# Input stage: RMS statistic moved from GpSimd to Vector reductions, rope tables deferred, and first projection units spread over four PSUM banks

A Trainium2 kernel in raw Bass, reviewed for correctness before it was run.

## The reference

~~~python
import jax, jax.numpy as jnp
from jax import lax
import numpy as np
D_MODEL = 2048
BATCH = 1
SEQ = 512
DEPTH = 1
D_PLE = 256
RMS_EPS = 1e-6
POOL_WINDOWS = (2, 4, 8, 16)
N_POOL_GROUPS = 4
POOL_GROUP_DIM = 128
D_POOL = N_POOL_GROUPS * POOL_GROUP_DIM
N_HEADS = 12
QK_NOPE_DIM = 128
QK_ROPE_DIM = 64
QK_HEAD_DIM = QK_NOPE_DIM + QK_ROPE_DIM
V_HEAD_DIM = 128
Q_LORA_RANK = 512
KV_LORA_RANK = 512
D_ATTN = N_HEADS * V_HEAD_DIM
ROPE_THETA = 10000.0
Q_BLOCK = 128
D_MIX = D_POOL + D_ATTN
D_IN = D_POOL + Q_LORA_RANK + KV_LORA_RANK + QK_ROPE_DIM
PEER_HEADS = 8
PEER_N_KEYS = 128
PEER_N_EXPERTS = PEER_N_KEYS * PEER_N_KEYS
PEER_TOPK = 16
PEER_HALF_DIM = 128
PEER_QUERY_DIM = 2 * PEER_HALF_DIM
PEER_TOKEN_CHUNK = 128
PEER_V_SCALE = 0.5
kernel_name = "hymba_pool_mla_peer_block"
def rmsnorm(x, g):
    xf = x.astype(jnp.float32)
    y = xf * lax.rsqrt(jnp.mean(xf * xf, axis=-1, keepdims=True) + RMS_EPS)
    return (y * g.astype(jnp.float32)).astype(x.dtype)
def rope_tables(positions):
    inv_freq = ROPE_THETA ** (-jnp.arange(0, QK_ROPE_DIM, 2, dtype=jnp.float32) / QK_ROPE_DIM)
    ang = positions.astype(jnp.float32)[..., None] * inv_freq
    return jnp.cos(ang), jnp.sin(ang)
def apply_rope(x, cos, sin):
    half = x.shape[-1] // 2
    x1, x2 = x[..., :half], x[..., half:]
    c = cos.astype(x.dtype)
    s = sin.astype(x.dtype)
    return jnp.concatenate([x1 * c - x2 * s, x2 * c + x1 * s], axis=-1)
def pool_mixer(xp, pool_w, pool_scale):
    b, s, _ = xp.shape
    xg = xp.astype(jnp.float32).reshape(b, s, N_POOL_GROUPS, POOL_GROUP_DIM)
    csum = jnp.cumsum(xg, axis=1)
    t = jnp.arange(s)
    outs = []
    for gi, w in enumerate(POOL_WINDOWS):
        c = csum[:, :, gi]
        lag = jnp.pad(c[:, :s - w], ((0, 0), (w, 0), (0, 0)))
        cnt = jnp.minimum(t + 1, w).astype(jnp.float32)[None, :, None]
        outs.append((c - lag) / cnt - xg[:, :, gi])
    pooled = jnp.stack(outs, axis=2).astype(xp.dtype)
    mixed = jnp.einsum('bsgc,gcd->bsgd', pooled, pool_w).reshape(b, s, D_POOL)
    return mixed * pool_scale
def mla_attention(q_c, kv_c, k_r, q_norm_g, w_uq, kv_norm_g, w_ukv, cos, sin):
    b, s, _ = q_c.shape
    q = (rmsnorm(q_c, q_norm_g) @ w_uq).reshape(b, s, N_HEADS, QK_HEAD_DIM)
    q_nope = q[..., :QK_NOPE_DIM]
    q_rope = apply_rope(q[..., QK_NOPE_DIM:], cos[:, :, None], sin[:, :, None])
    kv = (rmsnorm(kv_c, kv_norm_g) @ w_ukv).reshape(b, s, N_HEADS, QK_NOPE_DIM + V_HEAD_DIM)
    k_nope = kv[..., :QK_NOPE_DIM]
    v = kv[..., QK_NOPE_DIM:]
    k_rope = apply_rope(k_r, cos, sin)
    scale = QK_HEAD_DIM ** -0.5
    outs = []
    for qb in range(s // Q_BLOCK):
        q0 = qb * Q_BLOCK
        kend = q0 + Q_BLOCK
        sc = (jnp.einsum('bqhd,bkhd->bhqk', q_nope[:, q0:kend], k_nope[:, :kend])
              + jnp.einsum('bqhr,bkr->bhqk', q_rope[:, q0:kend], k_rope[:, :kend]))
        sc = sc.astype(jnp.float32) * scale
        causal = jnp.arange(kend)[None, :] <= (q0 + jnp.arange(Q_BLOCK))[:, None]
        sc = jnp.where(causal, sc, jnp.float32(-1e30))
        pr = jax.nn.softmax(sc, axis=-1).astype(v.dtype)
        outs.append(jnp.einsum('bhqk,bkhd->bqhd', pr, v[:, :kend]))
    o = jnp.concatenate(outs, axis=1)
    return o.reshape(b, s, D_ATTN)
def peer_ffn(xn, wq, sub_keys, u, v):
    b, s, d = xn.shape
    t = b * s
    xt = xn.reshape(t, d)
    q = (xt @ wq).reshape(t, PEER_HEADS, 2, PEER_HALF_DIM)
    sc = jnp.einsum('thpc,hpnc->thpn', q, sub_keys).astype(jnp.float32)
    top_v, top_i = lax.top_k(sc, PEER_TOPK)
    kk = PEER_TOPK * PEER_TOPK
    cand_v = (top_v[:, :, 0, :, None] + top_v[:, :, 1, None, :]).reshape(t, PEER_HEADS, kk)
    cand_id = (top_i[:, :, 0, :, None] * PEER_N_KEYS + top_i[:, :, 1, None, :]).reshape(t, PEER_HEADS, kk)
    best_v, best_pos = lax.top_k(cand_v, PEER_TOPK)
    expert = jnp.take_along_axis(cand_id, best_pos, axis=-1)
    gate = jax.nn.softmax(best_v, axis=-1).astype(xn.dtype)
    n_chunks = t // PEER_TOKEN_CHUNK
    def chunk_fn(args):
        xc, ec, gc = args
        hc = jnp.einsum('cd,chkd->chk', xc, u[ec])
        ac = gc * jax.nn.gelu(hc)
        return jnp.einsum('chk,chkd->cd', ac, v[ec])
    out = lax.map(chunk_fn, (
        xt.reshape(n_chunks, PEER_TOKEN_CHUNK, d),
        expert.reshape(n_chunks, PEER_TOKEN_CHUNK, PEER_HEADS, PEER_TOPK),
        gate.reshape(n_chunks, PEER_TOKEN_CHUNK, PEER_HEADS, PEER_TOPK)))
    return out.reshape(b, s, d)
def setup_inputs(seed: int = 0) -> dict:
    key = jax.random.key(seed)
    ks = jax.random.split(key, 24)
    f32 = jnp.float32
    nrm = lambda k, shape, sc: jax.random.normal(k, shape, f32) * sc
    gain = lambda k, shape: 1.0 + 0.02 * jax.random.normal(k, shape, f32)
    L = DEPTH
    return {
        "x": jax.random.normal(ks[0], (BATCH, SEQ, D_MODEL), f32),
        "p": jax.random.normal(ks[1], (DEPTH, BATCH, SEQ, D_PLE), f32),
        "positions": jnp.broadcast_to(jnp.arange(SEQ, dtype=jnp.int32), (BATCH, SEQ)),
        "mix_norm_g": gain(ks[2], (L, D_MODEL)),
        "w_in": nrm(ks[3], (L, D_MODEL, D_IN), D_MODEL ** -0.5),
        "pool_w": nrm(ks[4], (L, N_POOL_GROUPS, POOL_GROUP_DIM, POOL_GROUP_DIM), POOL_GROUP_DIM ** -0.5),
        "pool_scale": gain(ks[5], (L, D_POOL)),
        "q_norm_g": gain(ks[6], (L, Q_LORA_RANK)),
        "w_uq": nrm(ks[7], (L, Q_LORA_RANK, N_HEADS * QK_HEAD_DIM), Q_LORA_RANK ** -0.5),
        "kv_norm_g": gain(ks[8], (L, KV_LORA_RANK)),
        "w_ukv": nrm(ks[9], (L, KV_LORA_RANK, N_HEADS * (QK_NOPE_DIM + V_HEAD_DIM)), KV_LORA_RANK ** -0.5),
        "w_o": nrm(ks[10], (L, D_MIX, D_MODEL), D_MIX ** -0.5),
        "ffn_norm_g": gain(ks[11], (L, D_MODEL)),
        "peer_wq": nrm(ks[12], (L, D_MODEL, PEER_HEADS * PEER_QUERY_DIM), D_MODEL ** -0.5),
        "peer_sub_keys": nrm(ks[13], (L, PEER_HEADS, 2, PEER_N_KEYS, PEER_HALF_DIM), PEER_HALF_DIM ** -0.5),
        "peer_u": nrm(ks[14], (L, PEER_N_EXPERTS, D_MODEL), D_MODEL ** -0.5),
        "peer_v": nrm(ks[15], (L, PEER_N_EXPERTS, D_MODEL), PEER_V_SCALE),
        "ple_norm_g": gain(ks[16], (L, D_MODEL)),
        "ple_w_gate": nrm(ks[17], (L, D_MODEL, D_MODEL), D_MODEL ** -0.5),
        "ple_w_proj": nrm(ks[18], (L, D_PLE, D_MODEL), D_PLE ** -0.5),
        "final_norm_g": gain(ks[19], (D_MODEL,)),
    }
def reference(x, p, positions, mix_norm_g, w_in, pool_w, pool_scale, q_norm_g, w_uq,
              kv_norm_g, w_ukv, w_o, ffn_norm_g, peer_wq, peer_sub_keys, peer_u, peer_v,
              ple_norm_g, ple_w_gate, ple_w_proj, final_norm_g):
    cos, sin = rope_tables(positions)
    h = x
    o1 = D_POOL
    o2 = o1 + Q_LORA_RANK
    o3 = o2 + KV_LORA_RANK
    for i in range(DEPTH):
        z = rmsnorm(h, mix_norm_g[i]) @ w_in[i]
        y_pool = pool_mixer(z[..., :o1], pool_w[i], pool_scale[i])
        y_attn = mla_attention(z[..., o1:o2], z[..., o2:o3], z[..., o3:],
                               q_norm_g[i], w_uq[i], kv_norm_g[i], w_ukv[i], cos, sin)
        h = h + jnp.concatenate([y_pool, y_attn], axis=-1) @ w_o[i]
        h = h + peer_ffn(rmsnorm(h, ffn_norm_g[i]), peer_wq[i], peer_sub_keys[i], peer_u[i], peer_v[i])
        gate = jax.nn.sigmoid(rmsnorm(h, ple_norm_g[i]) @ ple_w_gate[i])
        h = h + gate * (p[i] @ ple_w_proj[i])
    return rmsnorm(h, final_norm_g)
_drawn_inputs = setup_inputs
def setup_inputs(seed=0):
    import zlib
    import numpy as np
    out = dict(_drawn_inputs(seed))
    spreads = {}
    factors = {'pool_scale': 18.488,
     'q_norm_g': 5.738,
     'kv_norm_g': 4.477,
     'ple_norm_g': 64.0,
     'final_norm_g': 8.472,
     'ffn_norm_g': 5.907}
    for name, (base, spread) in spreads.items():
        noise = np.random.default_rng([zlib.crc32(name.encode()), seed]).standard_normal(out[name].shape)
        drawn = base * np.exp(spread * noise) if base else spread * noise
        out[name] = __import__('jax').numpy.asarray(drawn.astype(out[name].dtype))
    for name, factor in factors.items():
        out[name] = (out[name] * factor).astype(out[name].dtype)
    return out
~~~

## The kernel before

This version passed the check below.

Parts that the change does not touch are left out, as marked.

~~~python
from contextlib import ExitStack
import concourse.bass as bass
import numpy as np
from concourse import mybir
F32 = mybir.dt.float32
F32R = mybir.dt.float32r
BF16 = mybir.dt.bfloat16
U32 = mybir.dt.uint32
I32 = mybir.dt.int32
ALU = mybir.AluOpType
ACT = mybir.ActivationFunctionType
AX = mybir.AxisListType
P = 128
T = 512
D = 2048
DC = D // P
TC = T // P
EPS = 1e-6
HEADS = 12
LC = 512 // P
QK = 192
SCALE = QK ** -0.5
WINDOWS = (2, 4, 8, 16)
PH = 8
TOPK = 16
NK = 128
HK = PH * TOPK
TD = 384
TCD = TD // P
D_PLE = 256
U_IN = 0
N_IN = 13
U_HEAD0 = U_IN + N_IN
HEAD_HALF = 6
U_V = U_HEAD0 + 1
N_V = HEADS // 4
U_HEAD = U_V + N_V - 1
U_WO = U_HEAD + HEADS
U_WQ = U_WO + DC
GROUP = 4
N_GROUPS = NK // GROUP
U_ALONE = U_WQ + 2 * PH + 2 * (PH - 1)
ALONE = 11
U_BLOCK = U_ALONE + ALONE
U_PEER = U_WQ + 2 * PH + N_GROUPS
PER_GROUP = 7
N_PEER = PER_GROUP * N_GROUPS
U_PROJ = U_PEER + N_PEER
U_GATE = U_PROJ + 2
C_IDENT, C_IOTA, C_MASK, C_DUP = 0, 128, 256, 384
C_GAIN = 512
G_MIX, G_FFN, G_PLE, G_FIN, G_Q, G_KV, G_POOL = (C_GAIN + o for o in (0, 16, 32, 48, 64, 68, 72))
N_GAIN = 76
TB = 32
N_TB = TD // TB
PUT_TB = P // TB
ONE_TB = N_TB - PUT_TB
OH = 8
ROWS = HK
EARLY = 16
PER_G = 8
G_DOT = (ROWS - EARLY) // PER_G
G_MIX = ROWS // PER_G
def build_block(nc, x_t, p_t, positions, gains, consts, rope_cols, pool_inv, w_in, pool_w, w_head, w_v,
                w_o, w_q, keys, u_t, u_rows, v, w_proj, w_gate, out_t):
    ctx = ExitStack()
    with ctx:
        base = (nc.sbuf_base + 63) // 64 * 64
        h_dram = nc.dram_tensor("spilled_scores", (N_GROUPS, P, TD), F32, kind="Internal").ap()
        g_dram = nc.dram_tensor("gate_matrix", (N_TB, P, NK, TB), F32, kind="Internal").ap()
        def at(name, offset, shape, dtype=F32):
            return nc.alloc_sbuf_tensor_at(name, shape, dtype, offset=base + offset)
        K = 1024
# ... lines 74 to 90 left out
        p_inv = at("p_inv", rest + 2 * K + 352, [P, 4, 16])
        neg_max = at("neg_max", rest + 2 * K + 640, [P, TC])
        row_sum = at("row_sum", rest + 2 * K + 672, [P, TC])
        row_inv = at("row_inv", rest + 2 * K + 704, [P, TC])
        rinv = at("rinv", rest + 3 * K, [P, T])
        table = at("table", rest + 5 * K, [P, T])
        acc = table
        x_rows = at("x_rows", rest + 7 * K, [P, D])
        zeros = x_rows
        expert = at("expert", rest + 15 * K, [P, PH, TOPK], U32)
        gate_rows = at("gate_rows", rest + 15 * K + 512, [P, ROWS])
        dots = at("dots", rest + 16 * K, [P, ROWS])
        mix = at("mix", rest + 16 * K + 512, [P, ROWS])
        ident_r = at("ident_r", rest + 17 * K, [P, P], F32R)
        rinv_col = at("rinv_col", rest + 17 * K + 512, [P, 2])
        z = at("z", h_at, [P, N_IN, T])
        win = [at(f"win{i}", h_at + (26 + 2 * i) * K, [P, T]) for i in range(2)]
        sq_x = at("sq_x", two, [P, DC, T])
        x_acc = at("x_acc", two + 32 * K, [P, T])
        pos_i = at("pos_i", two + 34 * K, [P, T], I32)
        ang = at("ang", two + 36 * K, [P, T])
        turn = at("turn", two + 38 * K, [P, T])
        mask_f = at("mask_f", two + 44 * K, [P, P])
        l_hi = [at(f"l_hi{i}", two + 16 * K * i, [P, LC, T], F32R) for i in range(2)]
        l_lo = [at(f"l_lo{i}", two + 16 * K * i + 8 * K, [P, LC, T], F32R) for i in range(2)]
        sq_l = at("sq_l", two + 32 * K, [P, LC, T])
        rinv_l = at("rinv_l", two + 42 * K, [P, T])
        q_n = at("q_n", two + 32 * K, [P, T])
        q_r = at("q_r", two + 34 * K, [P, T])
        k_n = at("k_n", two + 36 * K, [P, T])
        v_h = [at(f"v_h{i}", two + (38 + 2 * i) * K, [P, TC, P]) for i in range(2)]
        prob_t = at("prob_t", two + 42 * K, [P, TC, T])
        prob = at("prob", two + 50 * K, [P, TC * (TC + 1) // 2, P])
        key_p = at("key_p", two + 55 * K, [P, T])
        key_r = at("key_r", two + 57 * K, [P, T])
        pool_wt = at("pool_wt", two + 59 * K, [P, 4, P])
        dup = at("dup", two + 61 * K, [P, P])
        k_all = at("k_all", one, [P, 2 * PH, NK])
        q_f = [at(f"q_f{i}", one + (8 + 2 * i) * K, [P, T]) for i in range(2)]
        s_f = [at(f"s_f{i}", one + (12 + 2 * i) * K, [P, TC, NK]) for i in range(2)]
# ... lines 131 to 154 left out
        H = TD * 4
# ... lines 156 to 168 left out
        proj = at("proj", one, [P, DC, T])
        g_pre = at("g_pre", one + 56 * K, [P, T])
        g_sig = at("g_sig", one + 58 * K, [P, T])
        g_mul = at("g_mul", one + 60 * K, [P, T])
        bank = [ctx.enter_context(nc.psum_tensor(f"bank{i}", [P, T], F32)) for i in range(8)]
        def sem(name):
            return ctx.enter_context(nc.semaphore(name))
        raw_loaded = [sem(f"raw_loaded{s}") for s in range(2)]
        hi_ready = sem("hi_ready")
        lo_ready = sem("lo_ready")
        weights_used = sem("weights_used")
        const_in = sem("const_in")
        small_in = sem("small_in")
        x_in = [sem(f"x_in{i}") for i in range(4)]
        consts_done = sem("consts_done")
        x1_hi_ready = sem("x1_hi_ready")
        x1_ready = sem("x1_ready")
        sq_ready = sem("sq_ready")
        pool_step = sem("pool_step")
        win_step = sem("win_step")
        rope_step = sem("rope_step")
        rope_sin = sem("rope_sin")
        stat_sum, stat_var, stat_std, stat_inv = (sem(f"stat_{n}") for n in ("sum", "var", "std", "inv"))
        in_out = sem("in_out")
        lat_sq = sem("lat_sq")
        lat_norm = sem("lat_norm")
        lat_hi = sem("lat_hi")
        lat_ready = sem("lat_ready")
        key_turned = sem("key_turned")
        key_sum = sem("key_sum")
        key_ready = sem("key_ready")
        pooled = sem("pooled")
        pool_mixed = sem("pool_mixed")
        pool_hi = sem("pool_hi")
        x_again = sem("x_again")
        q_done, r_done = sem("q_done"), sem("r_done")
        act_proj = sem("act_proj")
# ... lines 206 to 263 left out
        PER_TOPK = 22
        ROPE_STEPS = 11
        ACC = DC + 1
        def a_slot(m, par):
            return m if m or not par else GROUP
        def head_block(j):
            return j if j < HEAD_HALF else j - HEAD_HALF + 8
        def chunk(tensor, n):
            if isinstance(n, int):
                return tensor[:, n, :]
# ... lines 274 to 290 left out
        def _(sp):
# ... lines 292 to 314 left out
            sp.dma_start(pool_wt[:, :, :], pool_w).then_inc(const_in, 16)
            sp.dma_start(pos_i[:, :], positions.to_broadcast([P, T])).then_inc(const_in, 16)
            with sp.Fori(1, N_IN) as n:
                load_unit(n, packed(w_in, n))
# ... lines 319 to 336 left out
            load_unit(U_WQ, packed(w_q, 0))
            sp.wait_ge(weights_used, U_WQ)
            sp.dma_start(k_all[:, :, :], keys).then_inc(keys_in, 16)
            load_unit(U_WQ + 1, packed(w_q, 1))
# ... lines 341 to 362 left out
            def load_g(g, par):
# ... lines 364 to 366 left out
                sp.dma_start(h_pre[par][:, :], h_dram[g]).then_inc(h_in[par], 16)
            def peer_group(g, par, first=False, last=False):
                if not first:
                    for m in range(1, GROUP - 1):
# ... lines 371 to 399 left out
        def _(pe):
# ... lines 401 to 404 left out
            def half_in(u, s):
                pe.wait_ge(lo_ready, 2 * u + 1 + s)
            def unit(u, slot, out, x_hi, x_lo, before=None, quarter_done=None):
                for b in range(16):
                    if b % 8 == 0:
# ... lines 410 to 412 left out
                    mm = passes(out, b, slot, x_hi(b), x_lo(b), b == 0, b == 15)
                    if b == 15:
                        mm.then_inc(weights_used, 1)
                    if quarter_done and b % 4 == 3:
                        quarter_done(b // 4)
            def all_x1(tensor):
                return lambda b: tensor[:, b, :]
            def all_x2(tensor):
                return lambda b: tensor[:, :, b, :]
            def dense_x2(tensor):
                return lambda b: tensor[:, 0:TCD, b, :]
            def unit_x1(u, slot, k, **more):
                unit(u, slot, bank[k][:, :], all_x1(x1_hi), all_x1(x1_lo), **more)
            def unit_x2(u, slot, k, **more):
                unit(u, slot, tokens(bank[k][:, :]), all_x2(x2_hi), all_x2(x2_lo), **more)
            def unit_dense(u, slot, k, **more):
                unit(u, slot, tokens(bank[k][:, 0:TD]), dense_x2(x2_hi), dense_x2(x2_lo), **more)
            def in_unit(u, slot):
                if not isinstance(u, int) or u >= 2:
                    pe.wait_ge(in_out, u - 1)
                unit_x1(u, slot, slot)
            unit_x1(0, 0, 0, before=lambda b: pe.wait_ge(x1_ready, b + 1))
            def x_sum(quarter):
                if quarter == 1:
                    pe.wait_ge(pool_step, DC - 1)
                    pe.matmul(bank[7][:, :], ones[:, :], x_acc[:, :], start=True, stop=True).then_inc(stat_sum, 1)
            unit_x1(1, 1, 1, quarter_done=x_sum)
            with pe.Fori(1, 3) as i:
                in_unit(2 * i, 0)
                in_unit(2 * i + 1, 1)
            def latent_sum(i):
                pe.wait_ge(lat_sq, i + 1)
                pe.wait_ge(stat_var, i + 1)
                for c in range(LC):
                    mm = pe.matmul(bank[7][:, :], ones[:, :], sq_l[:, c, :], start=(c == 0), stop=(c == LC - 1))
                mm.then_inc(stat_sum, 1)
            latent_sum(0)
            with pe.Fori(0, 2) as i:
                in_unit(2 * i + 6, 0)
                in_unit(2 * i + 7, 1)
            latent_sum(1)
            pe.wait_ge(key_turned, 1)
            pe.matmul(bank[6][:, :], dup[:, :], key_p[:, :], start=True, stop=True).then_inc(key_sum, 1)
            in_unit(10, 0)
            in_unit(11, 1)
            in_unit(12, 0)
            def project(part, u, slot, out, lat):
                for c in range(LC):
# ... lines 461 to 463 left out
                    mm = passes(out[:, :], blk, slot, l_hi[lat][:, c, :], l_lo[lat][:, c, :], c == 0, c == LC - 1)
                mm.then_inc((q_done, r_done, weights_used)[part], 1)
            def scores(hd):
                pe.wait_ge(act_proj, 2 * hd + 2)
# ... lines 468 to 476 left out
            def turn_probs(hd, t):
# ... lines 478 to 480 left out
                elif t >= 2:
                    pe.wait_ge(dve_turned if t == 2 else act_turned, 2 * hd + 1)
                out = bank[6 + t % 2]
                for c in range(t + 1):
# ... lines 485 to 508 left out
            pe.wait_ge(lat_ready, 2 * LC)
            pe.wait_ge(in_out, N_IN)
            project(0, U_HEAD0, U_HEAD0 % 2, bank[0], 0)
            project(1, U_HEAD0, U_HEAD0 % 2, bank[1], 0)
# ... lines 513 to 515 left out
            def values(n):
                slot = (U_V + n) % 2
                for t in range(TC):
# ... lines 519 to 524 left out
                    for c in range(LC):
# ... lines 526 to 531 left out
                        mm = pe.matmul(out, l_lo[1][:, c, ts], hi_c, start=False, stop=(c == LC - 1))
                    mm.then_inc(v_made if t < TC - 1 else weights_used, 1)
            for n in range(N_V - 1):
                values(n)
# ... lines 536 to 572 left out
            pe.wait_ge(acc_step, ACC)
            pe.matmul(bank[7][:, :], ones[:, :], acc[:, :], start=True, stop=True).then_inc(stat_sum, 1)
            unit_x2(U_WQ + 1, (U_WQ + 1) % 2, 1)
            pe.wait_ge(keys_in, 16)
# ... lines 577 to 610 left out
            pe.wait_ge(s_ready, 2 * PH - 1)
            pe.matmul(bank[2][:, 0:2], rinv[:, TD:T], ident[:, 0:2], start=True, stop=True).then_inc(col_made, 1)
            for e in range(1, 6):
                alone(e)
# ... lines 615 to 622 left out
            for e in range(6, ALONE):
                alone(e)
            def g_group(q, s, first=False):
                pe.wait_ge(oh_g, q + 1)
                for half in range(2):
# ... lines 628 to 654 left out
            def first_product(u, slot, b, scaled):
                if scaled is not None:
                    pe.wait_ge(e_scaled, scaled)
                unit_dense(u, slot, b)
            def second_product(g, par, q, u, slot, first=False):
                if q == 0:
                    pe.wait_ge(e_ready, GROUP * g + GROUP)
                half_in(u, 0)
                half_in(u, 1)
                for c in range(4):
                    if not (first and q == 0):
                        pe.wait_ge(v_added, 16 * g + 4 * q - 3 + c)
                    for m in range(GROUP):
                        a = a_slot(m, par)
                        mm = passes(bank[2 + c][:, 0:TD], 4 * m + c, slot, a_hi[a][:, :], a_lo[a][:, :],
                                    m == 0, m == GROUP - 1)
                    mm.then_inc(v_done if c < 3 else weights_used, 1)
            def peer_group(g, par, first=False, last=False, turn=False):
                for k, scaled in enumerate((g * GROUP, g * GROUP + 1, g * GROUP + 2)[:2 if last else 3]):
                    first_product(peer_unit(g, k), peer_slot(k, par), (1 + k + par) % 2,
# ... lines 675 to 691 left out
            for n in range(DC):
# ... lines 693 to 695 left out
                if n >= 4:
                    pe.wait_ge(dve_proj_out if n % 2 else act_proj_out, n // 2 - 1)
                elif n >= 2:
                    pe.wait_ge(v_added, 16 * N_GROUPS - 5 + n)
                for c in range(2):
                    mm = passes(bank[n % 4][:, :], b + c, u % 2, pt_hi[:, c, :], pt_lo[:, c, :], c == 0, c == 1)
                mm.then_inc(weights_used if n % 8 == 7 else proj_done, 1)
            pe.wait_ge(x3_ready, DC)
            pe.wait_ge(act_proj_out, DC // 2)
            pe.wait_ge(dve_proj_out, DC // 2)
            unit_x2(U_GATE, U_GATE % 2, 0)
            pe.wait_ge(acc_step, 2 * ACC)
            pe.matmul(bank[7][:, :], ones[:, :], acc[:, :], start=True, stop=True).then_inc(stat_sum, 1)
            unit_x2(U_GATE + 1, (U_GATE + 1) % 2, 1)
            with pe.Fori(1, DC // 2) as i:
# ... lines 711 to 713 left out
            pe.wait_ge(acc_step, 3 * ACC)
            pe.matmul(bank[7][:, :], ones[:, :], acc[:, :], start=True, stop=True).then_inc(stat_sum, 1)
        @block.scalar
        def _(act):
            def hi(u, slot, halves=(0, 1), n=8):
                for s in halves:
                    act.wait_ge(raw_loaded[s], 16 * u + 16)
                    if s == 0 and not (isinstance(u, int) and u < 2):
                        act.wait_ge(weights_used, u - 1)
                    act.activation(w_hi[slot][:, 8 * s:8 * s + n, :], raw[s][:, 0:n, :], ACT.Copy)\
                       .then_inc(hi_ready, 1)
            def alone():
                act.wait_ge(small_in, 16)
            def std(k, buf):
                act.wait_ge(stat_var, k + 1)
                act.activation(buf[:, :], buf[:, :], ACT.Sqrt).then_inc(stat_std, 1)
            act.wait_ge(small_in, 16)
            for i in range(4):
                if i < 2:
                    hi(0, 0, halves=(i,))
                act.wait_ge(x_in[i], 16)
                for c in range(4 * i, 4 * i + 4):
                    act.activation(x1_hi[:, c, :], h[:, c, :], ACT.Copy, scale=gain[:, c:c + 1])\
                       .then_inc(x1_hi_ready, 1)
                if i == 3:
                    hi(1, 1)
                for c in range(4 * i, 4 * i + 4):
                    act.activation(sq_x[:, c, :], h[:, c, :], ACT.Square).then_inc(sq_ready, 1)
            act.wait_ge(rope_step, ROPE_STEPS)
            act.activation(table[:, :], ang[:, :], ACT.Sin).then_inc(rope_sin, 1)
            std(0, rinv)
            with act.Fori(0, 2) as i:
                hi(2 * i + 2, 0)
                hi(2 * i + 3, 1)
            def latent_sq(i):
                act.wait_ge(in_out, 4 * i + 4)
                act.activation(sq_l[:, :, :], z[:, 4 * i:4 * i + 4, :], ACT.Square).then_inc(lat_sq, 1)
            def latent_hi(i):
                for c in range(LC):
                    act.wait_ge(lat_norm, 4 * i + c + 1)
                    act.activation(l_hi[i][:, c, :], z[:, 4 * i + c, :], ACT.Copy).then_inc(lat_hi, 1)
            hi(6, 0)
            latent_sq(0)
            std(1, rinv_l)
            latent_hi(0)
            with act.Fori(0, 2) as i:
                hi(2 * i + 7, 1)
                hi(2 * i + 8, 0)
            latent_sq(1)
            hi(11, 1)
            std(2, rinv_l)
            latent_hi(1)
# ... lines 766 to 772 left out
            def head_k(u):
                act.wait_ge(weights_used, u + 1)
                act.activation(k_n[:, :], bank[0][:, :], ACT.Copy).then_inc(act_proj, 1)
            def head_turned(hd, t):
# ... lines 777 to 818 left out
            def residual_out(n, k):
# ... lines 820 to 825 left out
                if not isinstance(n, int):
                    alone()
                    act.wait_ge(acc_step, n)
                act.activation(bank[2 + k][:, :], chunk(h, n), ACT.Square).then_inc(h_sq, 1)
            residual_out(0, 0)
            residual_out(1, 1)
# ... lines 832 to 841 left out
            def spill(n, k, u):
                if not isinstance(n, int) or n >= 1:
                    alone()
                    act.wait_ge(spill_stored, 16 * n)
                act.wait_ge(weights_used, u + 1)
                act.activation(h_out[:, :], bank[4 + k][:, 0:TD], ACT.Copy).then_inc(spill_out, 1)
                act.wait_ge(spill_out, n + 1)
# ... lines 849 to 887 left out
            def g_evict(b, s, q):
                for half in range(2):
                    act.wait_ge(g_done, 2 * ((TB // OH) * b + q) + half + 1)
                    t0 = OH * q + 4 * half
                    act.activation(g_blk[s][:, :, t0:t0 + 4].rearrange("p i t -> p t i"),
                                   bank[6 + half][:, :].rearrange("p (t i) -> p t i", i=NK), ACT.Copy)\
                       .then_inc(g_out, 1)
            def g_block(b, s, last=False):
                g_evict(b, s, 0)
                hi(b + U_BLOCK + 1, (U_BLOCK + 1 + s) % 2, halves=(0,))
# ... lines 898 to 921 left out
            def third_hi(c):
# ... lines 923 to 926 left out
                if c >= 2:
                    act.wait_ge(acc_step, ACC + c)
                act.activation(sq_h[c % 2][:, :], h[:, c, :], ACT.Square).then_inc(h3_sq, 1)
            def peer_group(g, par, first=False, last=False):
                p = g * GROUP + 1
                if first:
# ... lines 933 to 975 left out
            std(4, rinv)
            def gate_out(n, k, more=True):
                if more:
                    hi(n + U_GATE + 1, (U_GATE + 1 + k) % 2)
# ... lines 980 to 982 left out
                act.wait_ge(h_end, n + 1)
                act.activation(bank[2 + k][:, :], chunk(h, n), ACT.Square).then_inc(end_sq, 1)
            act.wait_ge(gate_pre, 1)
            act.activation(g_sig[:, :], g_pre[:, :], ACT.Sigmoid).then_inc(gate_sig, 1)
            act.wait_ge(h_end, 1)
            act.activation(bank[2][:, :], h[:, 0, :], ACT.Square).then_inc(end_sq, 1)
            with act.Fori(0, (DC - 2) // 2) as i:
                gate_out(2 * i + 1, 1)
# ... lines 991 to 994 left out
        def _(dve):
            def lo(u, slot, halves=(0, 1), n=8):
                for s in halves:
                    dve.wait_ge(hi_ready, 2 * u + s + 1)
                    dve.tensor_tensor(w_lo[slot][:, 8 * s:8 * s + n, :], raw[s][:, 0:n, :],
                                      w_hi[slot][:, 8 * s:8 * s + n, :].bitcast(F32), ALU.subtract)\
                       .then_inc(lo_ready, 1)
            def inverse(k, buf, n):
                dve.wait_ge(stat_sum, k + 1)
                dve.tensor_scalar(buf[:, :], bank[7][:, :], 1.0 / n, EPS, ALU.mult, ALU.add).then_inc(stat_var, 1)
                dve.wait_ge(stat_std, k + 1)
                dve.reciprocal(buf[:, :], buf[:, :]).then_inc(stat_inv, 1)
                dve.wait_ge(stat_inv, k + 1)
            dve.memset(ones[:, :], 1.0).then_inc(consts_done, 1)
            for c in range(DC):
                if c % 4 == 0 and c < 8:
                    lo(0, 0, halves=(c // 4,))
                dve.wait_ge(x1_hi_ready, c + 1)
                dve.scalar_tensor_tensor(x1_lo[:, c, :], h[:, c, :], gain[:, c:c + 1],
                                         x1_hi[:, c, :].bitcast(F32), ALU.mult, ALU.subtract).then_inc(x1_ready, 1)
            lo(1, 1)
            dve.wait_ge(const_in, 16 * 8)
            dve.tensor_copy(ident_b[:, :], ident[:, :]).then_inc(consts_done, 1)
            dve.tensor_copy(mask_b[:, :], mask_f[:, :]).then_inc(consts_done, 1)
            dve.tensor_copy(ident_r[:, :], ident[:, :]).then_inc(consts_done, 1)
            rope = [0]
            def rope_do(ins):
                rope[0] += 1
                ins.then_inc(rope_step, 1)
                dve.wait_ge(rope_step, rope[0])
            two_pi = 2 * np.pi
            c1 = 6.28125
            c2 = float(np.float32(round((two_pi - c1) * 2 ** 21) / 2 ** 21))
            c3 = float(np.float32(two_pi - c1 - c2))
            magic = 1.5 * 2 ** 23
            rope_do(dve.tensor_copy(ang[:, :], pos_i[:, :]))
            rope_do(dve.tensor_scalar(ang[:, :], ang[:, :], rope_c[:, 0:1], None, ALU.mult))
            rope_do(dve.tensor_scalar(turn[:, :], ang[:, :], 1 / two_pi, magic, ALU.mult, ALU.add))
            rope_do(dve.tensor_scalar(turn[:, :], turn[:, :], -magic, None, ALU.add))
            for c in (c1, c2, c3):
                rope_do(dve.scalar_tensor_tensor(ang[:, :], turn[:, :], -c, ang[:, :], ALU.mult, ALU.add))
            rope_do(dve.tensor_scalar(ang[:, :], ang[:, :], rope_c[:, 1:2], None, ALU.add))
            rope_do(dve.tensor_scalar(turn[:, :], ang[:, :], float(np.float32(np.pi)), -two_pi, ALU.is_gt, ALU.mult))
            rope_do(dve.tensor_tensor(ang[:, :], ang[:, :], turn[:, :], ALU.add))
            rope_do(dve.tensor_scalar(ang[:, :], ang[:, :], 3.1415925, -3.1415925, ALU.min, ALU.max))
            assert rope[0] == ROPE_STEPS
            inverse(0, rinv, D)
            def in_evict(u, slot):
                dve.wait_ge(weights_used, u + 1)
                dve.tensor_tensor(chunk(z, u), bank[slot][:, :], rinv[:, :], ALU.mult).then_inc(in_out, 1)
            def latent(i):
                inverse(i + 1, rinv_l, LC * P)
                for c in range(LC):
                    zc = z[:, 4 * i + c, :]
                    dve.scalar_tensor_tensor(zc, zc, gain[:, G_Q - C_GAIN + 4 * i + c:G_Q - C_GAIN + 4 * i + c + 1],
                                             rinv_l[:, :], ALU.mult, ALU.mult).then_inc(lat_norm, 1)
                for c in range(LC):
                    dve.wait_ge(lat_hi, 4 * i + c + 1)
                    dve.tensor_tensor(l_lo[i][:, c, :], z[:, 4 * i + c, :], l_hi[i][:, c, :].bitcast(F32),
                                      ALU.subtract).then_inc(lat_ready, 1)
            in_evict(0, 0)
            with dve.Fori(0, 2) as i:
                lo(2 * i + 2, 0)
                in_evict(2 * i + 1, 1)
                lo(2 * i + 3, 1)
                in_evict(2 * i + 2, 0)
            lo(6, 0)
            in_evict(5, 1)
            latent(0)
            with dve.Fori(0, 2) as i:
                lo(2 * i + 7, 1)
                in_evict(2 * i + 6, 0)
                lo(2 * i + 8, 0)
                in_evict(2 * i + 7, 1)
            dve.wait_ge(in_out, 9)
            dve.wait_ge(rope_sin, 1)
            dve.tensor_tensor(key_p[:, :], z[:, 8, :], table[:, :], ALU.mult).then_inc(key_turned, 1)
            lo(11, 1)
            latent(1)
            in_evict(10, 0)
            lo(12, 0)
            in_evict(11, 1)
            lo(U_HEAD0, U_HEAD0 % 2, n=HEAD_HALF)
            in_evict(12, 0)
# ... lines 1079 to 1082 left out
            def values_out(n):
                for t in range(TC):
                    if t < TC - 1:
                        dve.wait_ge(v_made, (TC - 1) * n + t + 1)
                    else:
                        dve.wait_ge(weights_used, U_V + n + 1)
                    dve.tensor_copy(v_all[:, 4 + 4 * n:8 + 4 * n, t * P:(t + 1) * P],
                                    bank[6 + t % 2][:, :].rearrange("p (h d) -> p h d", h=4)).then_inc(v_out, 1)
# ... lines 1091 to 1139 left out
            def acc_add(a, n, b, squares):
                dve.wait_ge(squares, n + 1)
                dve.wait_ge(acc_step, ACC * a + n + 1)
                dve.tensor_tensor(acc[:, :], acc[:, :], bank[b][:, :], ALU.add).then_inc(acc_step, 1)
            acc_clear()
            dve.wait_ge(x_again, 64)
            with dve.Fori(0, DC // 2) as i:
                for k in range(2):
                    n = 2 * i + k
                    lo(n + U_WO + 1, (U_WO + 1 + k) % 2)
                    dve.wait_ge(weights_used, n + U_WO + 1)
                    dve.tensor_tensor(chunk(h, n), bank[k][:, :], chunk(h, n), ALU.add).then_inc(h_ready, 1)
                    dve.wait_ge(x2_hi_ready, n + 1)
                    dve.scalar_tensor_tensor(chunk2(x2_lo, n), tokens(chunk(h, n)),
# ... lines 1154 to 1160 left out
            def step_by_step(done):
                k = [0]
                def step(ins, max_next=False):
                    k[0] += 1
                    ins.then_inc(topk_step, 1)
# ... lines 1166 to 1170 left out
            def query_out(n, k, u):
                dve.wait_ge(weights_used, u + 1)
                dve.tensor_tensor(q_f[k][:, :], bank[k][:, :], rinv[:, :], ALU.mult).then_inc(q_ready, 1)
            LOWEST = -3.0e38
            def top16(step, values, index, src, cut, n):
# ... lines 1176 to 1300 left out
            BLOCK_DOT = {1: 12, 2: 13, 4: 14, 5: 15}
# ... lines 1302 to 1313 left out
            def scale(j, m, par, n, u=None, b=None):
# ... lines 1315 to 1317 left out
                else:
                    dve.wait_ge(weights_used, u + 1)
                    scores = bank[b]
                dve.tensor_tensor(h_s[:, :], scores[:, 0:TD], rinv[:, 0:TD], ALU.mult).then_inc(e_scaled, 1)
            def gate(j, m, par, n):
                dve.wait_ge(e_gelu, j + 1)
# ... lines 1324 to 1334 left out
            def add_acc(i):
                dve.wait_ge(acc_turned, i + 1)
                hc = h[:, 4 * i:4 * i + 4, TD:T]
                dve.tensor_tensor(hc, tokens(bank[6 + i % 2][:, :]), hc, ALU.add).then_inc(acc_added, 1)
            def peer_group(g, g2, par, first=False, last=False, rows=lambda s: None, turn=False):
                p = g * GROUP + 1
                if first:
# ... lines 1342 to 1371 left out
                for q in range(4):
                    k = 3 + q - (1 if last else 0)
                    lo(peer_unit(g, k + 1), peer_slot(k + 1, par), halves=(0,))
                    for c in range(4):
                        if c < 3:
                            dve.wait_ge(v_done, 12 * g + 3 * q + c + 1)
                        else:
                            dve.wait_ge(weights_used, peer_unit(g, k) + 1)
                        hc = h[:, 4 * q + c, 0:TD]
                        dve.tensor_tensor(hc, bank[2 + c][:, 0:TD], hc, ALU.add).then_inc(v_added, 1)
                        if c == 0:
                            lo(peer_unit(g, k + 1), peer_slot(k + 1, par), halves=(1,))
# ... lines 1384 to 1420 left out
            for n in range(1, DC, 2):
                if n == 9:
                    lo(U_GATE, U_GATE % 2)
                if n % 8 == 7:
                    dve.wait_ge(weights_used, U_PROJ + n // 8 + 1)
                else:
                    dve.wait_ge(proj_done, n + 1 - n // 8)
# ... lines 1428 to 1430 left out
            acc_clear()
            def gate_out(n, k, more=True):
                if more:
                    lo(n + U_GATE + 1, (U_GATE + 1 + k) % 2)
                dve.wait_ge(weights_used, n + U_GATE + 1)
                dve.tensor_tensor(g_pre[:, :], bank[k][:, :], rinv[:, :], ALU.mult).then_inc(gate_pre, 1)
                dve.wait_ge(gate_sig, n + 1)
                dve.tensor_tensor(g_mul[:, :], g_sig[:, :], chunk(proj, n), ALU.mult).then_inc(gate_mul, 1)
                dve.wait_ge(gate_mul, n + 1)
                dve.tensor_tensor(chunk(h, n), chunk(h, n), g_mul[:, :], ALU.add).then_inc(h_end, 1)
                acc_add(2, n, 2 + k, end_sq)
            gate_out(0, 0, more=False)
            with dve.Fori(0, (DC - 2) // 2) as i:
                gate_out(2 * i + 1, 1)
                gate_out(2 * i + 2, 0)
            gate_out(DC - 1, 1, more=False)
            inverse(5, rinv, D)
            for c in range(DC):
                dve.scalar_tensor_tensor(proj[:, c, :], h[:, c, :],
                                         gain[:, G_FIN - C_GAIN + c:G_FIN - C_GAIN + c + 1], rinv[:, :],
                                         ALU.mult, ALU.mult).then_inc(fin_ready, 1)
        @block.gpsimd
        def _(pool):
            pool.memset(zeros[:, :], 0.0).then_inc(zeros_made, 1)
            for c in range(1, DC):
                pool.wait_ge(sq_ready, c + 1)
                if c > 1:
                    pool.wait_ge(pool_step, c - 1)
                pool.tensor_tensor(x_acc[:, :], sq_x[:, 0, :] if c == 1 else x_acc[:, :], sq_x[:, c, :], ALU.add)\
                    .then_inc(pool_step, 1)
            steps = [0]
            def win_do(ins):
                steps[0] += 1
                ins.then_inc(win_step, 1)
                pool.wait_ge(win_step, steps[0])
            for g, w in enumerate(WINDOWS):
                if g:
                    pool.wait_ge(pooled, g)
                pool.wait_ge(in_out, 10 + g)
                src, i = z[:, 9 + g, :], 0
                for e in range(g + 1):
                    s = 2 ** e
                    win_do(pool.tensor_tensor(win[i][:, s:T], src[:, s:T], src[:, 0:T - s], ALU.add))
                    win_do(pool.tensor_copy(win[i][:, 0:s], src[:, 0:s]))
                    src, i = win[i][:, :], 1 - i
                win_do(pool.tensor_scalar(win[i][:, w:T], src[:, w:T], 1.0 / w, None, ALU.mult))
                win_do(pool.tensor_tensor(win[i][:, 0:w], src[:, 0:w], p_inv[:, g, 0:w], ALU.mult))
                pool.tensor_tensor(z[:, 9 + g, :], win[i][:, :], z[:, 9 + g, :], ALU.subtract).then_inc(pooled, 1)
            def copy_v(hd, k):
                pool.tensor_copy(v_h[k][:, :, :].rearrange("p c d -> p (c d)"), chunk(v_all, hd + 4))\
                    .then_inc(v_copied, 1)
            pool.wait_ge(v_out, 4 * N_V)
            copy_v(0, 0)
            copy_v(1, 1)
            with pool.Fori(1, HEADS // 2) as i:
                for k in range(2):
                    pool.wait_ge(mixed, 2 * i + k - 1)
                    copy_v(2 * i + k, k)
            def put_gate_of(hd, k):
                if k == 0:
                    pool.wait_ge(topk_step, PER_TOPK * (hd + 1))
                    if hd:
                        pool.wait_ge(gates_put, 16 * TOPK * hd)
                pool.indirect_dma_start(g_dram.rearrange("b j i t -> (b j i t)").unsqueeze(1),
                                        bass.IndirectOffsetOnAxis(ap=cell[:, hd, k:k + 1], axis=0),
                                        put_gate[:, hd, k:k + 1], None, compute_op=ALU.add)\
                    .then_inc(gates_put, 16)
            def load_row(k):
# ... lines 1499 to 1505 left out
                if before >= 0:
                    pool.wait_ge(row_done, before + 1)
                pool.indirect_dma_start(row[b][:, :], None, u_rows if k < ROWS else v,
                                        bass.IndirectOffsetOnAxis(ap=expert[:, k % ROWS // TOPK, k % TOPK:k % TOPK + 1], axis=0))\
                    .then_inc(row_in[b], 16)
            pool.wait_ge(zeros_stored, 16 * 2 * PUT_TB)
            for hd in range(PH - 1):
                for k in range(TOPK):
                    put_gate_of(hd, k)
                    if hd == PH - 2 and k == TOPK // 2:
                        pool.wait_ge(rows_out, 4)
                        load_row(0)
                        load_row(1)
# ... lines 1519 to 1524 left out
            for s in range(2):
                pool.wait_ge(g_stored[s], 16 * (ONE_TB // 2))
            pool.memset(row_acc[:, :], 0.0).then_inc(acc_zero, 1)
            pool.wait_ge(e_scaled, 2)
            for k in range(EARLY + 2, 2 * ROWS):
                load_row(k)
            for c in range(DC):
                pool.wait_ge(h3_sq, c + 1)
                pool.wait_ge(acc_step, ACC + c + 1)
                pool.tensor_tensor(acc[:, :], acc[:, :], sq_h[c % 2][:, :], ALU.add).then_inc(acc_step, 1)
def _units(w, rows, cols):
    return np.ascontiguousarray(w.reshape(rows, P, cols, P).transpose(2, 1, 0, 3))
# ... lines 1537 to 1546 left out
def _rope_columns():
    freq = np.float32(10000.0) ** (-np.arange(0, 64, 2, dtype=np.float32) / np.float32(64))
    phase = np.repeat(np.array([np.pi / 2, np.pi / 2, np.pi, 0.0]), 32)
    return np.stack([np.tile(freq, 4), phase, np.arange(P) // TB * float(P * NK * TB) + np.arange(P) % TB], 1).astype(np.float32)
# ... lines 1551 to 1553 left out
def kernel(x, p, positions, mix_norm_g, w_in, pool_w, pool_scale, q_norm_g, w_uq, kv_norm_g, w_ukv, w_o,
# ... lines 1555 to 1588 left out
    aps = {n: nc.dram_tensor(f"in_{n}", v.shape, mybir.dt.from_np(v.dtype), kind="ExternalInput").ap()
           for n, v in arrays.items()}
    out = nc.dram_tensor("out_t", (P, DC, T), F32, kind="ExternalOutput").ap()
# ... lines 1592 to 1595 left out
~~~

## The change

The change shortens the start of the kernel, where the mean square of x gates every eviction of the input projection. The squares are now summed by two eight-chunk Vector reductions instead of a fifteen-step GpSimd chain, and two accumulating ones-matmuls join the halves. Units 2 and 3 get PSUM banks of their own, so TensorE keeps going before the norm is known. The rope angles are computed after the first evictions, with their scratch moved to other offsets.

~~~diff
--- before.py
+++ after.py
@@ -105,12 +105,12 @@
         rinv_col = at("rinv_col", rest + 17 * K + 512, [P, 2])
         z = at("z", h_at, [P, N_IN, T])
         win = [at(f"win{i}", h_at + (26 + 2 * i) * K, [P, T]) for i in range(2)]
         sq_x = at("sq_x", two, [P, DC, T])
-        x_acc = at("x_acc", two + 32 * K, [P, T])
-        pos_i = at("pos_i", two + 34 * K, [P, T], I32)
-        ang = at("ang", two + 36 * K, [P, T])
-        turn = at("turn", two + 38 * K, [P, T])
+        x_acc = [at(f"x_acc{i}", two + (46 + 2 * i) * K, [P, T]) for i in range(2)]
+        pos_i = at("pos_i", two + 54 * K, [P, T], I32)
+        ang = at("ang", two + 50 * K, [P, T])
+        turn = at("turn", two + 52 * K, [P, T])
         mask_f = at("mask_f", two + 44 * K, [P, P])
         l_hi = [at(f"l_hi{i}", two + 16 * K * i, [P, LC, T], F32R) for i in range(2)]
         l_lo = [at(f"l_lo{i}", two + 16 * K * i + 8 * K, [P, LC, T], F32R) for i in range(2)]
         sq_l = at("sq_l", two + 32 * K, [P, LC, T])
@@ -183,9 +183,9 @@
         consts_done = sem("consts_done")
         x1_hi_ready = sem("x1_hi_ready")
         x1_ready = sem("x1_ready")
         sq_ready = sem("sq_ready")
-        pool_step = sem("pool_step")
+        x_added = sem("x_added")
         win_step = sem("win_step")
         rope_step = sem("rope_step")
         rope_sin = sem("rope_sin")
         stat_sum, stat_var, stat_std, stat_inv = (sem(f"stat_{n}") for n in ("sum", "var", "std", "inv"))
@@ -427,20 +427,24 @@
                 unit(u, slot, tokens(bank[k][:, :]), all_x2(x2_hi), all_x2(x2_lo), **more)
             def unit_dense(u, slot, k, **more):
                 unit(u, slot, tokens(bank[k][:, 0:TD]), dense_x2(x2_hi), dense_x2(x2_lo), **more)
             def in_unit(u, slot):
-                if not isinstance(u, int) or u >= 2:
+                if not isinstance(u, int) or u >= 6:
                     pe.wait_ge(in_out, u - 1)
+                elif u >= 4:
+                    pe.wait_ge(in_out, u - 3)
                 unit_x1(u, slot, slot)
-            unit_x1(0, 0, 0, before=lambda b: pe.wait_ge(x1_ready, b + 1))
             def x_sum(quarter):
                 if quarter == 1:
-                    pe.wait_ge(pool_step, DC - 1)
-                    pe.matmul(bank[7][:, :], ones[:, :], x_acc[:, :], start=True, stop=True).then_inc(stat_sum, 1)
-            unit_x1(1, 1, 1, quarter_done=x_sum)
-            with pe.Fori(1, 3) as i:
-                in_unit(2 * i, 0)
-                in_unit(2 * i + 1, 1)
+                    pe.wait_ge(x_added, 2)
+                    pe.matmul(bank[7][:, :], ones[:, :], x_acc[0][:, :], start=True, stop=False)
+                    pe.matmul(bank[7][:, :], ones[:, :], x_acc[1][:, :], start=False, stop=True).then_inc(stat_sum, 1)
+            unit_x1(0, 0, 0, before=lambda b: pe.wait_ge(x1_ready, b + 1))
+            unit_x1(1, 1, 1)
+            unit_x1(2, 0, 2, quarter_done=x_sum)
+            unit_x1(3, 1, 3)
+            in_unit(4, 0)
+            in_unit(5, 1)
             def latent_sum(i):
                 pe.wait_ge(lat_sq, i + 1)
                 pe.wait_ge(stat_var, i + 1)
                 for c in range(LC):
@@ -734,18 +738,19 @@
                 act.wait_ge(x_in[i], 16)
                 for c in range(4 * i, 4 * i + 4):
                     act.activation(x1_hi[:, c, :], h[:, c, :], ACT.Copy, scale=gain[:, c:c + 1])\
                        .then_inc(x1_hi_ready, 1)
-                if i == 3:
-                    hi(1, 1)
-                for c in range(4 * i, 4 * i + 4):
-                    act.activation(sq_x[:, c, :], h[:, c, :], ACT.Square).then_inc(sq_ready, 1)
+            hi(1, 1)
+            for c in range(DC):
+                if c == 12:
+                    hi(2, 0)
+                act.activation(sq_x[:, c, :], h[:, c, :], ACT.Square).then_inc(sq_ready, 1)
+            hi(3, 1)
+            std(0, rinv)
+            hi(4, 0)
+            hi(5, 1)
             act.wait_ge(rope_step, ROPE_STEPS)
             act.activation(table[:, :], ang[:, :], ACT.Sin).then_inc(rope_sin, 1)
-            std(0, rinv)
-            with act.Fori(0, 2) as i:
-                hi(2 * i + 2, 0)
-                hi(2 * i + 3, 1)
             def latent_sq(i):
                 act.wait_ge(in_out, 4 * i + 4)
                 act.activation(sq_l[:, :, :], z[:, 4 * i:4 * i + 4, :], ACT.Square).then_inc(lat_sq, 1)
             def latent_hi(i):
@@ -1016,8 +1021,24 @@
             dve.wait_ge(const_in, 16 * 8)
             dve.tensor_copy(ident_b[:, :], ident[:, :]).then_inc(consts_done, 1)
             dve.tensor_copy(mask_b[:, :], mask_f[:, :]).then_inc(consts_done, 1)
             dve.tensor_copy(ident_r[:, :], ident[:, :]).then_inc(consts_done, 1)
+            def add_squares(i):
+                dve.wait_ge(sq_ready, 8 * i + 8)
+                dve.tensor_reduce(x_acc[i][:, :], sq_x[:, 8 * i:8 * i + 8, :].rearrange("p c t -> p t c"), AX.X, ALU.add)\
+                   .then_inc(x_added, 1)
+            def in_evict(u, slot):
+                dve.wait_ge(weights_used, u + 1)
+                dve.tensor_tensor(chunk(z, u), bank[slot][:, :], rinv[:, :], ALU.mult).then_inc(in_out, 1)
+            add_squares(0)
+            lo(2, 0)
+            add_squares(1)
+            lo(3, 1)
+            inverse(0, rinv, D)
+            in_evict(0, 0)
+            in_evict(1, 1)
+            lo(4, 0)
+            in_evict(2, 2)
             rope = [0]
             def rope_do(ins):
                 rope[0] += 1
                 ins.then_inc(rope_step, 1)
@@ -1037,12 +1058,10 @@
             rope_do(dve.tensor_scalar(turn[:, :], ang[:, :], float(np.float32(np.pi)), -two_pi, ALU.is_gt, ALU.mult))
             rope_do(dve.tensor_tensor(ang[:, :], ang[:, :], turn[:, :], ALU.add))
             rope_do(dve.tensor_scalar(ang[:, :], ang[:, :], 3.1415925, -3.1415925, ALU.min, ALU.max))
             assert rope[0] == ROPE_STEPS
-            inverse(0, rinv, D)
-            def in_evict(u, slot):
-                dve.wait_ge(weights_used, u + 1)
-                dve.tensor_tensor(chunk(z, u), bank[slot][:, :], rinv[:, :], ALU.mult).then_inc(in_out, 1)
+            lo(5, 1)
+            in_evict(3, 3)
             def latent(i):
                 inverse(i + 1, rinv_l, LC * P)
                 for c in range(LC):
                     zc = z[:, 4 * i + c, :]
@@ -1051,14 +1070,9 @@
                 for c in range(LC):
                     dve.wait_ge(lat_hi, 4 * i + c + 1)
                     dve.tensor_tensor(l_lo[i][:, c, :], z[:, 4 * i + c, :], l_hi[i][:, c, :].bitcast(F32),
                                       ALU.subtract).then_inc(lat_ready, 1)
-            in_evict(0, 0)
-            with dve.Fori(0, 2) as i:
-                lo(2 * i + 2, 0)
-                in_evict(2 * i + 1, 1)
-                lo(2 * i + 3, 1)
-                in_evict(2 * i + 2, 0)
+            in_evict(4, 0)
             lo(6, 0)
             in_evict(5, 1)
             latent(0)
             with dve.Fori(0, 2) as i:
@@ -1451,14 +1465,8 @@
                                          ALU.mult, ALU.mult).then_inc(fin_ready, 1)
         @block.gpsimd
         def _(pool):
             pool.memset(zeros[:, :], 0.0).then_inc(zeros_made, 1)
-            for c in range(1, DC):
-                pool.wait_ge(sq_ready, c + 1)
-                if c > 1:
-                    pool.wait_ge(pool_step, c - 1)
-                pool.tensor_tensor(x_acc[:, :], sq_x[:, 0, :] if c == 1 else x_acc[:, :], sq_x[:, c, :], ALU.add)\
-                    .then_inc(pool_step, 1)
             steps = [0]
             def win_do(ins):
                 steps[0] += 1
                 ins.then_inc(win_step, 1)
~~~

## The check

The check is the build for the chip, then a run in the instruction-level simulator with its race detector on. The run must end, and the outputs must be finite and agree with the reference within bounds. The ways it can end:

A. it passes
B. a data race: two accesses to the same memory (SBUF, PSUM or DRAM) that nothing orders, a PSUM bank conflict among them
C. a semaphore race: a wait that different increments can meet, or an increment or clear that is not ordered with a wait and can change what the wait sees
D. deadlock or hang: instructions wait on each other for ever, whether the build finds the cycle, the simulator stops, or the run times out
E. NaN or inf turns up in an output or on the way
F. wrong values: finite, but they differ from the reference by more than the check allows
G. a read of memory that was never written or still holds another tile's data, or an access out of bounds
H. the build refuses the kernel: no space, an operand or instruction that the hardware rules do not allow, or a check of the builder such as low-precision accumulation
I. the chip stops the program with an error

## The review, before the run

**Statistic.** ScalarE writes `sq_x` and increments `sq_ready` 16 times. `add_squares(i)` waits for `8 * i + 8` and reduces exactly those eight chunks. The view "p c t -> p t c" is [128, 512, 8], so `AX.X` sums over c, in fp32.
- PE waits `x_added` 2, then runs start/no-stop and no-start/stop into `bank[7]`. Only the second matmul increments `stat_sum`, so `inverse(0)` still waits for 1.
- The open group of unit 2 is in bank 2, so the bank 7 `start` cannot clear its bits.

**PSUM banks.** Units 0 to 5 use banks 0, 1, 2, 3, 0, 1.
- Unit 4 waits `in_out` 1 (bank 0 evicted). Unit 5 waits 2 (bank 1 evicted).
- Unit 6 waits 5, which covers the eviction of unit 4. Unit 7 waits 6.
- Evictions run in order 0 to 5, reading banks 0, 1, 2, 3, 0, 1. Each waits `weights_used` u+1.
- Banks 2 and 3 are not needed again before PE's `in_out, N_IN` wait.

**Weight slots.** `hi` is called for 0, 1, 2, 3, 4, 5, 6 and `lo` in the same order, so `hi_ready` and `lo_ready` counts match their unit numbers. `hi(2, 0)` waits `weights_used` 1 and `hi(5, 1)` waits 4; both slots are free by then.

**Deadlock trace.** The risk is the new interleaving of three in-order engines.
- DVE finishes `x1_lo` and `lo(1, 1)` before `add_squares(0)`, so PE can finish units 0 and 1 alone.
- ACT gives squares 0 to 11 and then needs unit 0 done for `hi(2, 0)`; this is available. DVE meets `sq_ready` 8, then `lo(2, 0)`, then `sq_ready` 16.
- PE's wait for `x_added` falls after block 7 of unit 2, and needs only `lo(2)` and both reductions.
- `lo(3, 1)` precedes `inverse(0)`, and ACT issues `hi(3, 1)` before `std(0)`; it needs unit 1 only.
- `hi(4, 0)` needs unit 2, which completes after `x_sum`. `hi(5, 1)` needs unit 3, which needs `lo(3)` only.
- ACT waits for `rope_step` after `hi(5, 1)`. DVE reaches rope after `in_evict(2, 2)` and needs nothing later from ACT. `lo(5, 1)` then finds `hi_ready` at 12.
- `latent_sq(0)` waits `in_out` 4, supplied by `in_evict(3, 3)`. No cycle.

**SBUF reuse.** `x_acc` occupies two+46..50K, `ang` 50..52K, `turn` 52..54K and `pos_i` 54..56K.
- These overlap `prob_t` (42..50K), `prob` (50..55K) and `key_p` (55..57K), all written later.
- PE's read of `x_acc` precedes `stat_sum`, which DVE and then ACT follow. ACT reads `ang` before `rope_sin`, which DVE awaits before `key_p`. `pos_i` is consumed by the first rope step, and `rope_do` waits on each step.
- `mask_f` at 44K, `rinv_l` at 42K and `sq_l` at 32..40K are untouched.

**`z` over `h`.** `in_evict(0, 0)` overwrites x. It follows `inverse(0)`, which implies all 16 squares; `x1_lo` finished earlier on DVE. GpSimd's `win` writes over chunks 13 and 14 wait `in_out` 10, so dropping its `sq_ready` waits loses no order. `l_hi[0]` over `sq_x` waits `lat_norm`, after both reductions.

**Numerics.** The reduction order differs only by fp32 rounding. The remaining risk is a near-tie in expert selection moved by that rounding.

**Least trusted.** The `tensor_reduce` call is the least certain: its argument order and strided view cannot be compared with another visible use. An unseen remaining use of `pool_step` would also stop the build. Visible code has none.

Chances: A 88%, B 3%, C 1%, D 2%, E 0.5%, F 2%, G 1%, H 2%, I 0.5%.

Forecast: A

## The result

The version passed the check. It also gave the right result on a Trainium2 chip.

## An earlier try

An earlier version of this change failed with a data race:

~~~text
RaceCondition: Single-core race (core 0)
WRITE(sq_l_95) without proper synchronization with prior op READ(ang_88) which is Activation instruction #46, but this WRITE is only synchronized with Activation instructions through #45.
Prior Instruction I-7156 : ACT Activation wait:S[rope_step]>=11 out=[dt.float32@table_73_set:[[512, 128], [1, 512]]] in=[dt.float32@ang_88_set:[[512, 128], [1, 512]], 0, 1, 0] func=ActivationFunctionType.Sin  update:S[rope_sin]++1
Current Instruction I-7163 : ACT Activation wait:S[in_out]>=4 out=[dt.float32@sq_l_95_set:[[2048, 128], [1, 2048]]] in=[dt.float32@z_81_set:[[6656, 128], [1, 2048]], 0, 1, 0] func=ActivationFunctionType.Square  update:S[lat_sq]++1
~~~

From that version to this one:

~~~diff
--- before.py
+++ after.py
@@ -101,21 +101,21 @@
         gate_rows = at("gate_rows", rest + 15 * K + 512, [P, ROWS])
         dots = at("dots", rest + 16 * K, [P, ROWS])
         mix = at("mix", rest + 16 * K + 512, [P, ROWS])
         ident_r = at("ident_r", rest + 17 * K, [P, P], F32R)
         rinv_col = at("rinv_col", rest + 17 * K + 512, [P, 2])
         z = at("z", h_at, [P, N_IN, T])
         win = [at(f"win{i}", h_at + (26 + 2 * i) * K, [P, T]) for i in range(2)]
         sq_x = at("sq_x", two, [P, DC, T])
         x_acc = [at(f"x_acc{i}", two + (46 + 2 * i) * K, [P, T]) for i in range(2)]
-        pos_i = at("pos_i", two + 34 * K, [P, T], I32)
-        ang = at("ang", two + 36 * K, [P, T])
-        turn = at("turn", two + 38 * K, [P, T])
+        pos_i = at("pos_i", two + 54 * K, [P, T], I32)
+        ang = at("ang", two + 50 * K, [P, T])
+        turn = at("turn", two + 52 * K, [P, T])
         mask_f = at("mask_f", two + 44 * K, [P, P])
         l_hi = [at(f"l_hi{i}", two + 16 * K * i, [P, LC, T], F32R) for i in range(2)]
         l_lo = [at(f"l_lo{i}", two + 16 * K * i + 8 * K, [P, LC, T], F32R) for i in range(2)]
         sq_l = at("sq_l", two + 32 * K, [P, LC, T])
         rinv_l = at("rinv_l", two + 42 * K, [P, T])
         q_n = at("q_n", two + 32 * K, [P, T])
         q_r = at("q_r", two + 34 * K, [P, T])
         k_n = at("k_n", two + 36 * K, [P, T])
         v_h = [at(f"v_h{i}", two + (38 + 2 * i) * K, [P, TC, P]) for i in range(2)]
~~~

## Why

**Scratch offsets.** The earlier try decides this point, because it differs from this version only in the offsets of `pos_i`, `ang` and `turn`.
- In the earlier try `ang` lay at two + 36K to 38K. `sq_l` is [128, 4, 512] fp32 at two + 32K, so it covers 32K to 40K.
- In ACT's code order the Sin that reads `ang` comes first, then `hi(6, 0)`, then the Square that writes `sq_l`. The Square waits only for `in_out` 4, from `in_evict(3, 3)` on DVE.
- Between the rope steps and `in_evict(3, 3)`, DVE's last wait on ACT is `lo(5, 1)`, with `hi_ready` 12.
- One-based, ACT's activations are 2 (unit 0) + 16 + 2 (unit 1) + 16 + 2 + 2 + 1 (`std(0)`) + 2 + 2 = 45 up to the end of `hi(5, 1)`. Sin is the 46th. This matches "only synchronized with Activation instructions through #45".
- Before the change Sin stood ahead of `std(0, rinv)`, and DVE's wait on `stat_std` covered it. Deferring the rope removed that cover.

In this version `ang` is at 50K to 52K, so `sq_l` no longer touches it. Among the printed allocations, the next owner of those bytes is `prob` (50K to 55K). Before the key matmul, DVE waits `dve.wait_ge(rope_sin, 1)`, and PE waits `pe.wait_ge(key_turned, 1)`. Score work that follows on PE therefore carries the order from Sin. The lines that write `prob` are left out; the passing run covers them.

`pos_i` (54K to 56K) meets `prob` (50K to 55K) and `key_p` (55K to 57K), but in the printed code it is read only by the first rope step, which `rope_do` awaits.

**PSUM banks.** Units 0 to 5 use banks 0, 1, 2, 3, 0, 1. `pe.wait_ge(in_out, u - 3)` gives 1 for unit 4 and 2 for unit 5, the evictions of units 0 and 1. Unit 6 needs bank 0 evicted for unit 4, so it needs 5. It is issued in a `Fori` loop, so `not isinstance(u, int)` selects the first branch, and `u - 1` gives 5. Extending `u - 3` to unit 6 would give 3, which does not name the eviction of unit 4; the order would then rest on PE's wait for the weights, since DVE runs `in_evict(4, 0)` before `lo(6, 0)` (not run).

**The statistic.** Each reduction waits `8 * i + 8` squares. PE waits `x_added` 2, and only the second matmul, with `start=False`, increments `stat_sum`. A `start=True` there would drop the first half of the sum (not run).

**Interleaving.** Three orders keep the engines from waiting in a ring. The variants below are not run.
- DVE runs `lo(2, 0)` before `inverse(0, rinv, D)`. PE's sum follows block 7 of unit 2, which needs that `lo`. With `inverse` first, DVE would wait for `stat_sum` while PE waited for `lo_ready`.
- ACT runs `hi(3, 1)` before `std(0, rinv)`, and DVE runs `lo(3, 1)` before `inverse(0)`. With `std` first, ACT would wait for `stat_var` and DVE for `hi_ready`.
- ACT waits for `rope_step` after `hi(4, 0)`, and DVE runs `lo(4, 0)` before the rope. With ACT's wait first, the two would wait for each other.

**`z` over the input.** `in_evict(0, 0)` follows `inverse(0)`, hence all 16 squares. The earlier DVE reads of the input pass through `x1_ready`, PE and `weights_used`.

**Not settled.** No timing is shown, so the gain is unknown. It is also not shown whether the earlier try would have given wrong values; the detector reports only the missing order.

## On a chip

This version also gave the right result on a Trainium2 chip, so for that run the question is closed. A simulator pass alone would not show whether the new overlap of engines is faster, and no timing is shown. The Trainium skill, "PSUM — Partial Sum Buffer", says two engines on the same bank and quadrant at once raise an error on the chip, which makes the bank waits matter there too.

## The review in hindsight

The forecast was right. The deciding step was the byte-range check: it placed `ang` at 50 to 52K and noted that "`sq_l` at 32..40K are untouched". The earlier try failed on exactly that overlap. The deadlock trace and the bank counts also hold.

One step is looser than it reads. For the new neighbours the review says "all written later" and supports `ang` with "`rope_sin`, which DVE awaits before `key_p`". `key_p` starts at 55K and, of the moved buffers, overlaps only `pos_i`; the printed owner that follows `ang` is `prob`. Later in code order is not enough by itself, since the earlier try failed between two ACT instructions in code order. The start of the chain that closes it is printed: `rope_sin` to DVE, then `key_turned` to PE, with the scores later on PE. The lines that write `prob` are left out.

The `tensor_reduce` call, named as least trusted, built and ran correctly.

## What to carry to other kernels

When an instruction moves later in its engine's stream, list the buffers it reads and check who reuses those bytes next. The old position may have been ordered by a later wait on another engine that no longer covers it. A read and a later write of the same bytes on one engine still needed a semaphore path for the race detector here: find the last instruction the other engine waited for, and see whether the reader lies at or before it. When scratch is moved to other bytes, check that their previous owner is finished and that each write by their next owner follows a wait that covers the last read of the scratch.
